# A change to a kernel

A Trainium2 kernel in Tile. Each change is traced through the code before it is run; then its result is given, and at the end why.

## The inputs

From the reference program:

~~~python
D_MODEL = 1024
BATCH = 1
SEQ = 512
DEPTH = 1
GRID_W = 64
CTX_LEN = 256
EPS = 1e-6
N_MOD = 6
SSD_HEADS = 16
SSD_HEAD_DIM = 64
SSD_INNER = SSD_HEADS * SSD_HEAD_DIM
SSD_GROUPS = 2
SSD_REP = SSD_HEADS // SSD_GROUPS
SSD_STATE = 128
SSD_CONV = 5
SSD_CHUNK = 128
SSD_XBC = SSD_INNER + 2 * SSD_GROUPS * SSD_STATE
CONV_DIM = 768
CONV_WIDTH = 31
POOL_DIM = 768
POOL_WINDOWS = (2, 4, 8, 16)
POOL_GROUPS = len(POOL_WINDOWS)
POOL_GROUP_DIM = POOL_DIM // POOL_GROUPS
POOL_OUT_DIM = D_MODEL // POOL_GROUPS
N_BRANCH = 3
FFN_HIDDEN = -(-(8 * D_MODEL) // (3 * 256)) * 256
IN_WIDTHS = (SSD_INNER, SSD_XBC, 2 * SSD_HEADS, 2 * CONV_DIM, POOL_DIM, N_BRANCH * D_MODEL)
IN_DIM = sum(IN_WIDTHS)
SPLIT_POINTS = tuple(int(v) for v in np.cumsum(IN_WIDTHS)[:-1])
kernel_name = 'hybrid_ssd_conformer_pool_dit_block'
_first_inputs = setup_inputs
~~~

The reference program's inputs, by name, type and shape:

~~~text
x: float32 [1, 512, 1024]
c: float32 [1, 1024]
ctx: float32 [1, 256, 1024]
c_ctx: float32 [1024]
w_ada: float32 [1, 1024, 6144]
b_ada: float32 [1, 6144]
norm1_g: float32 [1, 1024]
norm2_g: float32 [1, 1024]
w_in: float32 [1, 1024, 7968]
ssd_conv_w: float32 [1, 5, 1536]
ssd_conv_b: float32 [1, 1536]
ssd_a_log: float32 [1, 2, 16]
ssd_dt_bias: float32 [1, 2, 16]
ssd_d: float32 [1, 16]
ssd_norm_g: float32 [1, 1024]
ssd_w_out: float32 [1, 1024, 1024]
cv_dw_w: float32 [1, 31, 768]
cv_dw_b: float32 [1, 768]
cv_ln_g: float32 [1, 768]
cv_ln_b: float32 [1, 768]
cv_w_out: float32 [1, 768, 1024]
pool_w: float32 [1, 4, 192, 256]
pool_scale: float32 [1, 1024]
w_out: float32 [1, 1024, 1024]
ffn_w_gate: float32 [1, 1024, 2816]
ffn_w_up: float32 [1, 1024, 2816]
ffn_w_down: float32 [1, 2816, 1024]
final_g: float32 [1024]
~~~

## The kernel

This version passes the check below.

~~~python
from collections import deque
from contextlib import ExitStack
import concourse.bass as bass
import concourse.tile as tile
from concourse import mybir
from concourse._compat import with_exitstack
F32 = mybir.dt.float32
F32R = mybir.dt.float32r
AF = mybir.ActivationFunctionType
ALU = mybir.AluOpType
P = 128
T = 512
TC = 256
KT = 8
EPS = 1e-6
NFF = 22
VEC_FIELDS = [
    ("b_ada", 48),
    ("norm1_g", 8),
    ("norm2_g", 8),
    ("final_g", 8),
    ("conv_b", 12),
    ("conv_w", 60),
    ("dw_b", 6),
    ("dw_w", 186),
    ("ln_g", 6),
    ("ln_b", 6),
    ("pool_s", 8),
    ("ssd_g", 8),
    ("rowmask", 4),
]
VEC_OFF = {}
_o = 0
for _n, _w in VEC_FIELDS:
    VEC_OFF[_n] = _o
    _o += _w
NVEC = _o
@with_exitstack
def hybrid_block(ctx, tc, x, cx, cck, cc, wad0, wada, vec, prm, cst, inv, onehot, win, wdt, wcv, wpl, wso, wout, wgu, wdn, out):
    nc = tc.nc
    V = nc.vector
    S = nc.scalar
    PE = nc.tensor
    per = ctx.enter_context(tc.tile_pool(name="per", bufs=1))
    psum = ctx.enter_context(tc.tile_pool(name="psum", bufs=1, space=bass.MemoryType.PSUM))
    dram = ctx.enter_context(tc.tile_pool(name="dram", bufs=1, space=bass.MemoryType.DRAM))
    uid = [0]
    def nm(s):
        uid[0] += 1
        return f"{s}_{uid[0]}"
    def pt(pool, shape, tag, bufs, dt=F32):
        return pool.tile(shape, dt, tag=tag, name=nm(tag), bufs=bufs)
    def mmp():
        return pt(psum, [P, T], "mm", 3)
    def psp():
        return pt(psum, [P, T], "ps", 4)
    def tmp():
        return pt(per, [P, T], "tmp", 4)
    def ldt():
        return pt(per, [P, T], "ld", 3)
    vec_t = per.tile([P, NVEC], F32, tag="vec", name="vec_t")
    nc.scalar.dma_start(vec_t, vec)
    def vc(field, i, n=1):
        o = VEC_OFF[field] + i
        return vec_t[:, o : o + n]
    cst_t = per.tile([P, 5, P], F32, tag="cst", name="cst_t")
    ident, u_inc, l_inc, s_gt, s_lt = (cst_t[:, i, :] for i in range(5))
    inv_t = per.tile([P, 6, 8], F32, tag="inv", name="inv_t")
    prm_t = per.tile([P, 80], F32, tag="prm", name="prm_t")
    ones_t = {}
    for key, val in (("1024", 1.0 / 1024), ("768", 1.0 / 768), ("512", 1.0 / 512), ("1", 1.0)):
        ones_t[key] = per.tile([P, P], F32, tag="ones" + key, name="ones" + key)
        V.memset(ones_t[key], val)
    eps_t = per.tile([P, 1], F32, tag="eps", name="eps_t")
    V.memset(eps_t, EPS)
    mod_l = per.tile([P, 48], F32, tag="modl", name="mod_l")
    mod_c = per.tile([P, 16], F32, tag="modc", name="mod_c")
    m1_l = per.tile([P, 8], F32, tag="m1l", name="m1_l")
    m1_c = per.tile([P, 8], F32, tag="m1c", name="m1_c")
    m2_l = per.tile([P, 8], F32, tag="m2l", name="m2_l")
    neg = per.tile([P, 22], F32, tag="neg", name="neg")
    lng_n, ssg_n, fin_n = neg[:, 0:6], neg[:, 6:14], neg[:, 14:22]
    def load_raw(src, n):
        raw = pt(per, [P, 1024], "wr", 3)
        nc.sync.dma_start(raw[:, :n], src)
        return raw
    def load_unit(src, n=1024):
        with tc.high_priority():
            raw = load_raw(src, n)
            hi = pt(per, [P, 1024], "whi", 3, F32R)
            lo = pt(per, [P, 1024], "wlo", 3, F32R)
            S.copy(hi[:, :n], raw[:, :n])
            V.tensor_tensor(lo[:, :n], raw[:, :n], hi[:, :n], ALU.subtract)
        return hi, lo
    def split(dst_hi, dst_lo, src):
        S.copy(dst_hi, src)
        V.tensor_tensor(dst_lo, src, dst_hi, ALU.subtract)
    def mm3(o, w, col, rhs, first, last):
        hi, lo = w
        rh, rl = rhs
        PE.matmul(o, hi[:, col : col + P], rh, start=first, stop=False)
        PE.matmul(o, hi[:, col : col + P], rl, start=False, stop=False)
        PE.matmul(o, lo[:, col : col + P], rh, start=False, stop=last)
    def rnorm(ms, n, r):
        y0 = tmp()[:, :n]
        S.activation(y0, ms, AF.Abs_reciprocal_sqrt, bias=eps_t)
        a = tmp()[:, :n]
        V.tensor_tensor(a, y0, y0, ALU.mult)
        V.scalar_tensor_tensor(a, ms, EPS, a, ALU.add, ALU.mult)
        V.scalar_tensor_tensor(r, a, 3.0, y0, ALU.subtract, ALU.mult)
    def ada(idx, sil, dst, di, src):
        raw = load_raw(src, 1024)
        V.tensor_tensor_reduce(
            raw, raw, sil, 1.0, vc("b_ada", idx), ALU.mult, ALU.add, dst[:, di : di + 1]
        )
    def mod_scale(dst, t, scale_col, g_col):
        V.scalar_tensor_tensor(dst[:, t : t + 1], scale_col, 1.0, g_col, ALU.add, ALU.mult)
        V.tensor_scalar(dst[:, t : t + 1], dst[:, t : t + 1], -0.5, None, ALU.mult)
    def sq_acc(acc, src, first, n):
        if first:
            S.activation(acc[:, :n], src, AF.Square)
        else:
            q = tmp()[:, :n]
            S.activation(q, src, AF.Square)
            V.tensor_tensor(acc[:, :n], acc[:, :n], q, ALU.add)
    ph1 = ExitStack()
    f1 = ph1.enter_context(tc.tile_pool(name="f1", bufs=1))
    def slot_a():
        return pt(f1, [P, 4, T], "A", 2)
    def slot_b(dt=F32R):
        return pt(f1, [P, T], "B", 12, dt)
    def slot_h(shape):
        return pt(f1, shape, "H", 2)
    def slot_v(shape=None, dt=F32):
        return pt(f1, shape or [P, T], "V", 6, dt)
    def slot_x(shape):
        return pt(per, shape, "X", 1)
    hh = []
    for t in range(KT):
        hh.append((pt(per, [P, T], "hh", 8, F32R), pt(per, [P, T], "hl", 8, F32R)))
    nc.scalar.dma_start(cst_t, cst)
    cct = per.tile([P, KT, 2], F32, tag="cct", name="cct")
    nc.scalar.dma_start(cct, cck)
    xs = []
    for t in range(KT):
        xt = slot_b(F32)
        nc.scalar.dma_start(xt, x[:, t, :])
        xs.append(xt)
    S.activation(cct, cct, AF.Silu)
    nc.scalar.dma_start(inv_t, inv)
    nc.scalar.dma_start(prm_t, prm)
    V.tensor_scalar(lng_n, vc("ln_g", 0, 6), -0.5, None, ALU.mult)
    V.tensor_scalar(ssg_n, vc("ssd_g", 0, 8), -0.5, None, ALU.mult)
    V.tensor_scalar(fin_n, vc("final_g", 0, 8), -0.5, None, ALU.mult)
    def norm_sum(tiles, n):
        acc = pt(per, [P, T], "sum", 1)
        for t, xt in enumerate(tiles):
            sq_acc(acc, xt, t == 0, n)
        ms = psp()[:, :n]
        PE.matmul(ms, ones_t["1024"], acc[:, :n], start=True, stop=True)
        r = acc[:, :n]
        rnorm(ms, n, r)
        return r
    def make_h(xt, r, n, m1, s1, hi, lo):
        u = tmp()[:, :n]
        V.tensor_tensor(u, xt, r, ALU.mult)
        f = tmp()[:, :n]
        S.activation(f, u, AF.Identity, bias=s1, scale=m1)
        split(hi, lo, f)
    def ada_block(blk):
        o = psp()[0:2, :]
        for hf in range(2):
            raw = slot_a() if hf == 0 else slot_h([P, 4, T])
            nc.sync.dma_start(raw, wad0[blk, :, 4 * hf : 4 * hf + 4, :])
            for k in range(4):
                PE.matmul(o, cct[:, 4 * hf + k, :], raw[:, k, :], start=hf + k == 0, stop=hf + k == 4)
        sb = tmp()[0:2, :]
        S.copy(sb, o)
        tp = psp()
        for q in range(4):
            PE.transpose(tp[:, 2 * q : 2 * q + 2], sb[:, q * P : (q + 1) * P], ident[0:2, 0:2])
        t3 = tp[:, 0:8].rearrange("p (q c) -> p q c", c=2)
        bi = blk * 4
        V.tensor_tensor(mod_l[:, bi : bi + 4], t3[:, :, 0], vc("b_ada", bi, 4), ALU.add)
        V.tensor_tensor(mod_c[:, bi : bi + 4], t3[:, :, 1], vc("b_ada", bi, 4), ALU.add)
    r = norm_sum(xs, T)
    for half in range(2):
        ada_block(2 + half)
        ada_block(half)
        hs = slice(4 * half, 4 * half + 4)
        ss = slice(8 + 4 * half, 12 + 4 * half)
        for m1, mod in ((m1_l, mod_l), (m1_c, mod_c)):
            V.scalar_tensor_tensor(m1[:, hs], mod[:, ss], 1.0, vc("norm1_g", 4 * half, 4), ALU.add, ALU.mult)
            V.tensor_scalar(m1[:, hs], m1[:, hs], -0.5, None, ALU.mult)
        for t in range(4 * half, 4 * half + 4):
            make_h(xs[t], r, T, m1_l[:, t : t + 1], mod_l[:, t : t + 1], *hh[t])
    bg = deque()
    def add_bg(name, gen):
        bg.append((name, gen))
    def pump(us):
        while us > 0 and bg:
            try:
                us -= next(bg[0][1])
            except StopIteration:
                bg.popleft()
    def need(name):
        while any(b[0] == name for b in bg):
            pump(0.1)
    def win_tile(i):
        w = load_unit(win[i])
        o = mmp()
        for k in range(KT):
            mm3(o, w, k * P, hh[k], k == 0, k == KT - 1)
        return o
    acc_cv = [slot_a(), slot_a()]
    def acv(j):
        return acc_cv[j // 3][:, j % 3, :]
    def conv31(j, pad):
        accs = [acv(2 * j + e).rearrange("p (r w) -> p r w", w=64) for e in range(2)]
        for e in range(2):
            i = 2 * j + e
            S.activation(
                accs[e], pad[:, e, :, 0:64], AF.Identity, bias=vc("dw_b", i), scale=vc("dw_w", i * 31)
            )
        for k in range(1, 31):
            for e in range(2):
                i = 2 * j + e
                V.scalar_tensor_tensor(
                    accs[e], pad[:, e, :, k : k + 64], vc("dw_w", i * 31 + k), accs[e], ALU.mult, ALU.add
                )
            yield 1.33
    def ln_gen(res):
        mu = psp()
        for j in range(6):
            PE.matmul(mu, ones_t["768"], acv(j), start=j == 0, stop=j == 5)
        acc = pt(per, [P, T], "sum", 1)
        for j in range(6):
            V.tensor_tensor(acv(j), acv(j), mu, ALU.subtract)
            sq_acc(acc, acv(j), j == 0, T)
            yield 1.2
        var = psp()
        PE.matmul(var, ones_t["768"], acc, start=True, stop=True)
        r = acc
        rnorm(var, T, r)
        yield 1.9
        for j in range(6):
            V.tensor_tensor(acv(j), acv(j), r, ALU.mult)
            S.activation(acv(j), acv(j), AF.Silu, bias=vc("ln_b", j), scale=lng_n[:, j : j + 1])
            hi, lo = slot_b(), slot_b()
            split(hi, lo, acv(j))
            res.append((hi, lo))
            yield 1.2
    iw = 0
    for j in range(3):
        pad = slot_h([P, 2, 8, 94])
        nc.gpsimd.memset(pad[:, :, :, 0:15], 0.0)
        nc.gpsimd.memset(pad[:, :, :, 79:94], 0.0)
        for e in range(2):
            ob = win_tile(iw)
            sg = tmp()
            S.activation(sg, ob, AF.Sigmoid)
            pump(3.5)
            oa = win_tile(iw + 1)
            iw += 2
            V.tensor_tensor(
                pad[:, e, :, 15:79],
                oa.rearrange("p (r w) -> p r w", w=64),
                sg.rearrange("p (r w) -> p r w", w=64),
                ALU.mult,
            )
            pump(3.0)
        add_bg("conv31", conv31(j, pad))
    cvy = []
    add_bg("ln", ln_gen(cvy))
    def pool_tile(i, o, res):
        pad = pt(per, [P, 1024], "wr", 3).rearrange("p (r w) -> p r w", w=64)
        nc.gpsimd.memset(pad[:, 0:4, :], 0.0)
        nc.gpsimd.memset(pad[:, 12:16, :], 0.0)
        u = o.rearrange("p (r w) -> p r w", w=64)
        S.copy(pad[:, 4:12, :], u)
        dst = tmp()
        d3 = dst.rearrange("p (r w) -> p r w", w=64)
        def shift_add(r0, r1, d):
            V.tensor_tensor(pad[:, r0:r1, :], pad[:, r0:r1, :], pad[:, r0 + d : r1 + d, :], ALU.add)
        def put(sl, src):
            n = sl.stop - sl.start
            V.tensor_tensor(d3[sl], src, inv_t[sl, i, :].unsqueeze(2).to_broadcast([n, 8, 64]), ALU.mult)
        full, low, high = slice(0, P), slice(0, 64), slice(64, P)
        if i == 0:
            shift_add(3, 11, 1)
            put(full, pad[:, 3:11, :])
        elif i == 1:
            shift_add(2, 12, 1)
            put(low, pad[low, 3:11, :])
            shift_add(2, 10, 2)
            put(high, pad[high, 2:10, :])
        elif i == 2:
            shift_add(2, 12, 1)
            shift_add(2, 10, 2)
            put(full, pad[:, 2:10, :])
        elif i == 5:
            shift_add(4, 8, 4)
            shift_add(4, 6, 2)
            shift_add(4, 5, 1)
            put(full, pad[:, 4:5, :].to_broadcast([P, 8, 64]))
        else:
            shift_add(0, 14, 1)
            shift_add(0, 12, 2)
            shift_add(0, 8, 4)
            if i == 3:
                put(full, pad[:, 0:8, :])
            else:
                put(low, pad[low, 0:8, :])
                put(high, pad[high, 4:5, :].to_broadcast([64, 8, 64]))
        V.tensor_tensor(d3, d3, u, ALU.subtract)
        hi, lo = slot_b(), slot_b()
        split(hi, lo, dst)
        res.append((hi, lo))
    mrg = dram.tile([P, KT, T], F32, name="mrg")
    g0d = dram.tile([P, KT, T], F32, name="g0d")
    ltd = dram.tile([2, P, T], F32, name="ltd")
    hc = []
    def ctx_gen():
        xc = slot_x([P, KT, TC])
        nc.sync.dma_start(xc, cx)
        xs_c = [xc[:, t, :] for t in range(KT)]
        r = norm_sum(xs_c, TC)
        yield 6.0
        for t in range(KT):
            h = pt(f1, [P, 2, TC], "B", 12, F32R)
            make_h(xs_c[t], r, TC, m1_c[:, t : t + 1], mod_c[:, t : t + 1], h[:, 0, :], h[:, 1, :])
            hc.append((h[:, 0, :], h[:, 1, :]))
            yield 1.3
    plp = []
    for half in range(2):
        for i in range(3 * half, 3 * half + 3):
            o = win_tile(iw)
            iw += 1
            pool_tile(i, o, plp)
            pump(0.5)
        if half == 0:
            add_bg("ctx", ctx_gen())
            bg.rotate(1)
        pw = load_unit(wpl[half])
        for m in range(4 * half, 4 * half + 4):
            o = win_tile(iw)
            iw += 1
            sg = tmp()
            S.activation(sg, o, AF.Sigmoid)
            g = m // 2
            oy = mmp()
            for q, kt in enumerate(((0, 1), (1, 2), (3, 4), (4, 5))[g]):
                col = ((g % 2) * 2 + q) * 256 + (m % 2) * P
                mm3(oy, pw, col, plp[kt], q == 0, q == 1)
            gp = tmp()
            V.scalar_tensor_tensor(gp, oy, vc("pool_s", m), sg, ALU.mult, ALU.mult)
            nc.sync.dma_start(mrg[:, m, :], gp)
            pump(4.0)
    need("ctx")
    w = load_unit(wdt)
    o = mmp()
    oc = psp()
    for k in range(KT):
        mm3(o, w, k * P, hh[k], k == 0, k == KT - 1)
    for k in range(KT):
        mm3(oc[:, :TC], w, k * P, hc[k], k == 0, k == KT - 1)
    dts = f1.tile([P, 6, 32], F32, tag="dts", name="dts")
    dte = f1.tile([P, 14, 32], F32, tag="dte", name="dte")
    wdec = f1.tile([P, 6, 32], F32, tag="wdec", name="wdec")
    dta = f1.tile([P, 6, 32], F32, tag="dta", name="dta")
    ea = f1.tile([P, 32], F32, tag="ea", name="ea")
    lt = [f1.tile([P, T], F32R, tag=f"lt{d}", name=f"lt{d}") for d in range(2)]
    rt = f1.tile([P, T], F32R, tag="rt", name="rt")
    rs = f1.tile([P, T], F32, tag="rs", name="rs")
    nc.sync.dma_start(rs, onehot)
    dtr = tmp()
    S.copy(dtr[0:32, :], o[0:32, :])
    dtrc = tmp()
    S.copy(dtrc[0:32, :TC], oc[0:32, :TC])
    pst = psp()
    for z in range(6):
        src = dtr[0:32, z * P : (z + 1) * P] if z < 4 else dtrc[0:32, (z - 4) * P : (z - 3) * P]
        PE.transpose(pst[:, z * 32 : (z + 1) * 32], src, ident[0:32, 0:32])
    def dt_gen():
        n = 192
        v = slot_v()[:, :n]
        V.tensor_tensor(
            v.rearrange("p (z c) -> p z c", c=32),
            pst[:, :n].rearrange("p (z c) -> p z c", c=32),
            prm_t[:, 0:32].unsqueeze(1).to_broadcast([P, 6, 32]),
            ALU.add,
        )
        e = slot_v()[:, :n]
        S.activation(e, v, AF.Abs)
        S.activation(e, e, AF.Exp, scale=-1.0)
        q = slot_v()[:, :n]
        V.tensor_scalar(q, e, 2.0, None, ALU.add)
        V.reciprocal(q, q)
        V.tensor_tensor(e, e, q, ALU.mult)
        yield 2.5
        t2 = slot_v()[:, :n]
        V.tensor_tensor(t2, e, e, ALU.mult)
        V.tensor_scalar(q, t2, 1.0 / 19, None, ALU.mult)
        for c in (17, 15, 13, 11, 9, 7, 5, 3):
            V.scalar_tensor_tensor(q, q, 1.0 / c, t2, ALU.add, ALU.mult)
        V.scalar_tensor_tensor(q, q, 1.0, e, ALU.add, ALU.mult)
        V.tensor_scalar(v, v, 0.0, None, ALU.max)
        dflat = dts.rearrange("p z c -> p (z c)")
        V.scalar_tensor_tensor(dflat, q, 2.0, v, ALU.mult, ALU.add)
        yield 4.0
        S.activation(ea, prm_t[:, 32:64], AF.Exp)
        a = dta
        V.scalar_tensor_tensor(a, dts, -1.0, ea.unsqueeze(1).to_broadcast([P, 6, 32]), ALU.mult, ALU.mult)
        pc = psp()
        p3 = pc[:, :448].rearrange("p (z c) -> p z c", c=32)
        for d, (inc, st) in enumerate(((u_inc, s_gt), (l_inc, s_lt))):
            hs = slice(16 * d, 16 * d + 16)
            PE.matmul(p3[:, 0:4, hs], inc, a[:, 0:4, hs], start=True, stop=True)
            PE.matmul(p3[:, 4:8, hs], st, a[:, 0:4, hs], start=True, stop=True)
            far = 0 if d == 0 else 1
            near = 1 - far
            PE.matmul(p3[:, 8 + near, hs], st, a[:, 4 + near, hs], start=True, stop=True)
            PE.matmul(p3[:, 8 + far, hs], st, a[:, 4 + far, hs], start=True, stop=False)
            PE.matmul(p3[:, 8 + far, hs], ones_t["1"], a[:, 4 + near, hs], start=False, stop=True)
        PE.matmul(p3[:, 10:14, :], ones_t["1"], a[:, 0:4, :], start=True, stop=True)
        S.activation(dte.rearrange("p z c -> p (z c)"), pc[:, :448], AF.Exp)
        V.tensor_tensor(wdec, dts, dte[:, 4:10, :], ALU.mult)
        yield 1.0
        for d, inc in enumerate((u_inc, l_inc)):
            ap = slot_v([P, 4, P])
            V.memset(ap, 0.0)
            a5 = a[:, 0:4, 16 * d : 16 * d + 16].rearrange("p z (u j) -> p z u j", j=4)
            ap5 = ap.rearrange("p z (u j) -> p z u j", j=32)
            for z in range(4):
                V.tensor_copy(ap5[:, z, :, 0:4], a5[:, z])
                V.tensor_copy(ap5[:, z, :, 4:8], a5[:, z])
            pl = psp()
            for z in range(4):
                PE.matmul(pl[:, z * P : (z + 1) * P], ap[:, z, :], inc, start=True, stop=True)
            hi = slot_v(dt=F32R)
            lo = slot_v(dt=F32R)
            S.copy(hi, pl)
            V.tensor_tensor(lo, pl, hi, ALU.subtract)
            hm = tmp()
            S.activation(hm, hi, AF.Identity, bias=vc("rowmask", 2 + d), scale=vc("rowmask", 0))
            V.scalar_tensor_tensor(lt[d], lo, vc("rowmask", 1), hm, ALU.mult, ALU.add)
            nc.sync.dma_start(ltd[d], lt[d].bitcast(F32))
            yield 4.0
    for _ in dt_gen():
        pass
    bt = f1.tile([P, 2, T], F32, tag="bt", name="bt")
    ct = f1.tile([P, 2, T], F32, tag="ct", name="ct")
    btok = f1.tile([P, 4, 2, P], F32, tag="btok", name="btok")
    btokc = f1.tile([P, 2, 2, P], F32, tag="btokc", name="btokc")
    state = {}
    def conv5(i, pads, dsts):
        accs = []
        for pad, n in pads:
            a = slot_v()[:, :n] if n == T else state["cacc"]
            S.activation(a, pad[:, 0:n], AF.Identity, bias=vc("conv_b", i), scale=vc("conv_w", i * 5))
            accs.append(a)
        for k in range(1, 5):
            for (pad, n), a in zip(pads, accs):
                V.scalar_tensor_tensor(a, pad[:, k : k + n], vc("conv_w", i * 5 + k), a, ALU.mult, ALU.add)
            yield 1.1
        for (pad, n), a, d in zip(pads, accs, dsts):
            S.activation(d if d is not None else a, a, AF.Silu)
        return_vals = accs
        state["acc", i] = return_vals
    def xbc_gen(i, pads):
        if i in (8, 9):
            g = i - 8
            yield from conv5(i, pads, [bt[:, g, :], None])
            bc = state.pop(("acc", i))[1]
            tp = psp()
            for z in range(4):
                PE.transpose(tp[:, z * P : (z + 1) * P], bt[:, g, z * P : (z + 1) * P], ident)
            S.copy(btok[:, :, g, :], tp.rearrange("p (z n) -> p z n", n=P))
            tp = psp()
            for z in range(2):
                PE.transpose(tp[:, z * P : (z + 1) * P], bc[:, z * P : (z + 1) * P], ident)
            S.copy(btokc[:, :, g, :], tp[:, :TC].rearrange("p (z n) -> p z n", n=P))
            yield 0.2
        elif i >= 10:
            yield from conv5(i, pads, [ct[:, i - 10, :]])
        else:
            yield from conv5(i, pads, [None, None])
            a, ac = state.pop(("acc", i))
            tp = psp()
            for z in range(4):
                PE.transpose(tp[:, z * P : (z + 1) * P], a[:, z * P : (z + 1) * P], ident)
            S.copy(state["xtok"][:, :, i * P : (i + 1) * P], tp.rearrange("p (z n) -> p z n", n=P))
            tpc = psp()
            for z in range(2):
                PE.transpose(tpc[:, z * P : (z + 1) * P], ac[:, z * P : (z + 1) * P], ident)
            xw = slot_v([P, 2, 2, P])
            for d in range(2):
                V.tensor_tensor(
                    xw[:, d, :, :].rearrange("p z (h c) -> p z h c", c=64),
                    tpc[:, :TC].rearrange("p (z h c) -> p z h c", h=2, c=64),
                    wdec[:, 4:6, 16 * d + 2 * i : 16 * d + 2 * i + 2].unsqueeze(3).to_broadcast([P, 2, 2, 64]),
                    ALU.mult,
                )
            st = psp()
            for d in range(2):
                for z in range(2):
                    PE.matmul(
                        st[:, d * P : (d + 1) * P], btokc[:, z, i // 4, :], xw[:, d, z, :], start=z == 0, stop=z == 1
                    )
            S.copy(state["pinit"][:, :, i * P : (i + 1) * P], st[:, :TC].rearrange("p (d n) -> p d n", n=P))
            yield 1.0
    state["xtok"] = slot_x([P, 4, 1024])
    state["pinit"] = None
    for i in (8, 9, 10, 11, 0, 1, 2, 3, 4, 5, 6, 7):
        lat = i >= 10
        w = load_unit(win[iw])
        iw += 1
        o = mmp()
        for k in range(KT):
            mm3(o, w, k * P, hh[k], k == 0, k == KT - 1)
        pad = slot_v([P, 516])
        V.memset(pad[:, 0:2], 0.0)
        V.memset(pad[:, 514:516], 0.0)
        S.copy(pad[:, 2:514], o)
        pads = [(pad, T)]
        if not lat:
            oc = psp()
            for k in range(KT):
                mm3(oc[:, :TC], w, k * P, hc[k], k == 0, k == KT - 1)
            padc = slot_v([P, 516])
            state["cacc"] = padc[:, 260:516]
            padc = padc[:, 0:260]
            V.memset(padc[:, 0:2], 0.0)
            V.memset(padc[:, 258:260], 0.0)
            S.copy(padc[:, 2:258], oc[:, :TC])
            pads.append((padc, TC))
        if state["pinit"] is None and i == 0:
            need("conv31")
            state["pinit"] = slot_h([P, 2, 1024])
        for _ in xbc_gen(i, pads):
            pass
        pump(1.0)
    need("ln")
    sz = [None, None]
    def z_tile(g, t):
        if sz[g] is None:
            sz[g] = slot_a()
        i = z0 + g * 4 + t
        o = win_tile(i)
        S.activation(sz[g][:, t, :], o, AF.Silu)
    def g0_tile(m):
        o = win_tile(g00 + m)
        sg = tmp()
        S.activation(sg, o, AF.Sigmoid)
        nc.sync.dma_start(g0d[:, m, :], sg)
    def g1_tile(m):
        mr = ldt()
        nc.sync.dma_start(mr, mrg[:, m, :])
        o = win_tile(g10 + m)
        sg = tmp()
        S.activation(sg, o, AF.Sigmoid)
        w = load_unit(wcv[m], 768)
        oy = mmp()
        for k in range(6):
            mm3(oy, w, k * P, cvy[k], k == 0, k == 5)
        V.tensor_tensor(sg, oy, sg, ALU.mult)
        V.tensor_tensor(mr, sg, mr, ALU.add)
        nc.sync.dma_start(mrg[:, m, :], mr)
    g10 = iw
    z0 = iw + 8
    g00 = iw + 16
    y_hl = []
    def ssd_gen(g):
        xtok = state["xtok"]
        pinit = state["pinit"]
        gs = slice(g * 512, (g + 1) * 512)
        prun = slot_h([P, 4, 512])
        def h3(ap):
            return ap.rearrange("p (h c) -> p h c", c=64)
        def bc(ap):
            return ap.unsqueeze(2).to_broadcast([P, 8, 64])
        def heads(d):
            return slice(16 * d + 8 * g, 16 * d + 8 * g + 8)
        def step(d, z, src, dst):
            xw = slot_v()
            V.tensor_tensor(h3(xw), h3(xtok[:, z, gs]), bc(wdec[:, z, heads(d)]), ALU.mult)
            sp = psp()
            PE.matmul(sp, btok[:, z, g, :], xw, start=True, stop=True)
            V.tensor_tensor(h3(dst), h3(src), bc(dte[:, 10 + z, heads(d)]), ALU.mult)
            V.tensor_tensor(dst, dst, sp, ALU.add)
        pb = {3: pinit[:, 1, gs]}
        for z in (3, 2, 1):
            pb[z - 1] = prun[:, z - 1, :]
            step(1, z, pb[z], pb[z - 1])
            yield 1.9
        pf = pinit[:, 0, gs]
        for z in range(4):
            zs = slice(z * P, (z + 1) * P)
            cb = psp()
            PE.matmul(cb[:, :P], bt[:, g, zs], ct[:, g, zs], start=True, stop=True)
            cbm = pt(f1, [P, 2, P], "cbm", 2)
            V.tensor_tensor(cbm[:, 0, :], cb[:, :P], u_inc, ALU.mult)
            V.tensor_tensor(cbm[:, 1, :], cb[:, :P], l_inc, ALU.mult)
            v = slot_v()
            yo = psp()
            PE.matmul(yo, ct[:, g, zs], pf, start=True, stop=True)
            V.tensor_tensor(h3(v), h3(yo), bc(dte[:, z, heads(0)]), ALU.mult)
            v2 = slot_v()
            yo = psp()
            PE.matmul(yo, ct[:, g, zs], pb[z], start=True, stop=True)
            V.tensor_tensor(h3(v2), h3(yo), bc(dte[:, z, heads(1)]), ALU.mult)
            V.tensor_tensor(v, v, v2, ALU.add)
            yield 2.2
            xd = slot_v()
            for h in range(8):
                S.activation(
                    xd[:, h * 64 : (h + 1) * 64],
                    xtok[:, z, g * 512 + h * 64 : g * 512 + (h + 1) * 64],
                    AF.Identity,
                    scale=prm_t[:, 64 + 8 * g + h : 65 + 8 * g + h],
                )
            V.tensor_tensor(v, v, xd, ALU.add)
            if z < 3:
                dst = prun[:, 3, :] if z % 2 == 0 else pinit[:, 0, gs]
                step(0, z, pf, dst)
                pf = dst
            yield 2.5
            for d in range(2):
                for uu in (2 * g, 2 * g + 1):
                    r0 = 32 * uu + 8 + 2 * d
                    nc.sync.dma_start(
                        rs[r0 : r0 + 2, :].rearrange("i (j l) -> i j l", l=P),
                        ltd[d, 32 * uu : 32 * uu + 8, zs].rearrange("(i j) l -> i j l", i=2),
                    )
            hs = slice(64 * g, 64 * g + 64)
            S.copy(rt[hs, :], rs[hs, :])
            y = pt(psum, [P, 4, P], "y", 1)
            for u in range(2):
                uu = 2 * g + u
                pd = []
                for d in range(2):
                    rows = slice(32 * uu, 32 * uu + 32)
                    dp = psp()
                    PE.matmul(dp, lt[d][rows, zs], rt[rows, :], start=True, stop=True)
                    pd.append(dp)
                eb = slot_v()
                S.copy(eb, pd[1])
                V.tensor_tensor(eb, pd[0], eb, ALU.min)
                S.activation(eb, eb, AF.Exp)
                gt = slot_v()
                for j in range(4):
                    h = 8 * g + 4 * u + j
                    js = slice(j * P, (j + 1) * P)
                    S.activation(gt[:, js], cbm[:, 1, :], AF.Identity, scale=dts[:, z, 16 + h : 17 + h])
                    V.scalar_tensor_tensor(
                        gt[:, js], cbm[:, 0, :], dts[:, z, h : h + 1], gt[:, js], ALU.mult, ALU.add
                    )
                V.tensor_tensor(gt, gt, eb, ALU.mult)
                for j in range(4):
                    hg = 4 * u + j
                    ps = slice(64 * (hg % 2), 64 * (hg % 2) + 64)
                    cs = slice(hg * 64, hg * 64 + 64)
                    PE.matmul(y[ps, hg // 2, :], v[:, cs], ident, start=True, stop=False)
                    PE.matmul(
                        y[ps, hg // 2, :],
                        xtok[:, z, g * 512 + hg * 64 : g * 512 + hg * 64 + 64],
                        gt[:, j * P : (j + 1) * P],
                        start=False,
                        stop=True,
                    )
                yield 2.4
            yz = sz[g][:, :, zs]
            V.tensor_tensor(yz, y, yz, ALU.mult)
            sq = slot_v([P, 4, P])
            S.activation(sq, yz, AF.Square)
            V.tensor_tensor(sq[:, 0:2, :], sq[:, 0:2, :], sq[:, 2:4, :], ALU.add)
            ms = psp()
            PE.matmul(ms[:, :P], ones_t["512"], sq[:, 0, :], start=True, stop=False)
            PE.matmul(ms[:, :P], ones_t["512"], sq[:, 1, :], start=False, stop=True)
            r = pt(f1, [P, P], "r128", 1)
            rnorm(ms[:, :P], P, r)
            V.tensor_tensor(yz, yz, r.unsqueeze(1).to_broadcast([P, 4, P]), ALU.mult)
            yield 2.4
        for t in range(4):
            hi, lo = pt(per, [P, T], "hh", 8, F32R), pt(per, [P, T], "hl", 8, F32R)
            f = sz[g][:, t, :]
            S.activation(f, f, AF.Identity, scale=ssg_n[:, 4 * g + t : 4 * g + t + 1])
            split(hi, lo, f)
            y_hl.append((hi, lo))
        yield 2.4
    for t in range(4):
        z_tile(0, t)
    add_bg("ssd0", ssd_gen(0))
    for m in range(8):
        g1_tile(m)
        pump(5.0)
    for t in range(4):
        z_tile(1, t)
        pump(4.0)
    need("ssd0")
    add_bg("ssd1", ssd_gen(1))
    for m in range(8):
        g0_tile(m)
        pump(5.0)
    need("ssd1")
    sil2 = slot_h([P, 1024])
    nc.sync.dma_start(sil2, cc[0:1, :].to_broadcast([P, 1024]))
    S.activation(sil2, sil2, AF.Silu)
    mg = []
    for m in range(8):
        mr, g0 = ldt(), ldt()
        nc.sync.dma_start(mr, mrg[:, m, :])
        nc.sync.dma_start(g0, g0d[:, m, :])
        w = load_unit(wso[m])
        o = mmp()
        for k in range(KT):
            mm3(o, w, k * P, y_hl[k], k == 0, k == KT - 1)
        V.tensor_tensor(g0, o, g0, ALU.mult)
        V.tensor_tensor(mr, g0, mr, ALU.add)
        if m < 6:
            hi, lo = slot_b(), slot_b()
        else:
            a = pt(f1, [P, 4, T], "A", 2, F32R)
            hi, lo = a[:, 0, :], a[:, 1, :]
        split(hi, lo, mr)
        mg.append((hi, lo))
        ada(16 + m, sil2, mod_l, 16 + m, wada[m])
        ada(32 + m, sil2, mod_l, 32 + m, wada[16 + m])
    x1 = slot_x([P, KT, T])
    acc = pt(per, [P, T], "sum", 1)
    for m in range(8):
        xr = ldt()
        nc.sync.dma_start(xr, x[:, m, :])
        w = load_unit(wout[m])
        o = mmp()
        for k in range(KT):
            mm3(o, w, k * P, mg[k], k == 0, k == KT - 1)
        V.scalar_tensor_tensor(x1[:, m, :], o, mod_l[:, 16 + m : 17 + m], xr, ALU.mult, ALU.add)
        sq_acc(acc, x1[:, m, :], m == 0, T)
        ada(24 + m, sil2, mod_l, 24 + m, wada[8 + m])
        mod_scale(m2_l, m, mod_l[:, 32 + m : 33 + m], vc("norm2_g", m))
        if m >= 4:
            for q in (2 * m, 2 * m + 1):
                ada(32 + q, sil2, mod_l, 32 + q, wada[16 + q])
    ph1.close()
    ms = psp()
    PE.matmul(ms, ones_t["1024"], acc, start=True, stop=True)
    r = acc
    rnorm(ms, T, r)
    f2 = ctx.enter_context(tc.tile_pool(name="f2", bufs=1))
    h2 = []
    for t in range(KT):
        hi, lo = pt(per, [P, T], "hh", 8, F32R), pt(per, [P, T], "hl", 8, F32R)
        make_h(x1[:, t, :], r, T, m2_l[:, t : t + 1], mod_l[:, 24 + t : 25 + t], hi, lo)
        h2.append((hi, lo))
    hid = []
    for i in range(NFF):
        wg = load_unit(wgu[i, :, 0:1024])
        og = mmp()
        for k in range(KT):
            mm3(og, wg, k * P, h2[k], k == 0, k == KT - 1)
        sg = tmp()
        S.activation(sg, og, AF.Silu)
        wu = load_unit(wgu[i, :, 1024:2048])
        ou = mmp()
        for k in range(KT):
            mm3(ou, wu, k * P, h2[k], k == 0, k == KT - 1)
        V.tensor_tensor(sg, ou, sg, ALU.mult)
        hi, lo = pt(f2, [P, T], "fh", NFF, F32R), pt(f2, [P, T], "fl", NFF, F32R)
        split(hi, lo, sg)
        hid.append((hi, lo))
    acc = pt(per, [P, T], "sum", 1)
    for m in range(8):
        o = mmp()
        for k0, kn in ((0, 8), (8, 8), (16, 6)):
            w = load_unit(wdn[m, :, k0 * P : (k0 + kn) * P], kn * P)
            for k in range(kn):
                mm3(o, w, k * P, hid[k0 + k], k0 + k == 0, k0 + k == NFF - 1)
        V.scalar_tensor_tensor(x1[:, m, :], o, mod_l[:, 40 + m : 41 + m], x1[:, m, :], ALU.mult, ALU.add)
        sq_acc(acc, x1[:, m, :], m == 0, T)
    ms = psp()
    PE.matmul(ms, ones_t["1024"], acc, start=True, stop=True)
    r = acc
    rnorm(ms, T, r)
    for t in range(KT):
        ot = tmp()
        V.scalar_tensor_tensor(ot, x1[:, t, :], fin_n[:, t : t + 1], r, ALU.mult, ALU.mult)
        nc.sync.dma_start(out[:, t, :], ot)
def _layout(inputs):
    import numpy as np
    f = {k: np.asarray(v) for k, v in inputs.items()}
    def ch(v):
        v = np.asarray(v).reshape(-1, P)
        return v.T
    def act(a):
        return np.ascontiguousarray(a.T.reshape(-1, P, a.shape[0]).transpose(1, 0, 2))
    def tiles(w):
        k, n = w.shape
        t = w.reshape(k // P, P, n // P, P).transpose(2, 1, 0, 3)
        return np.ascontiguousarray(t.reshape(n // P, P, k))
    d = {}
    d["x"] = act(f["x"][0])
    d["cx"] = act(f["ctx"][0])
    d["cck"] = np.ascontiguousarray(np.stack([f["c"][0], f["c_ctx"]], axis=1).reshape(KT, P, 2).transpose(1, 0, 2))
    d["wad0"] = np.ascontiguousarray(f["w_ada"][0][:, :2048].reshape(KT, P, 4, T).transpose(2, 1, 0, 3))
    d["cc"] = np.ascontiguousarray(f["c"].reshape(1, 1024))
    d["wada"] = np.ascontiguousarray(f["w_ada"][0][:, 2048:].T.reshape(32, P, 1024))
    k = np.arange(P)
    rowmask = np.zeros((P, 4), np.float32)
    rowmask[:, 0] = (k % 32) < 4
    rowmask[:, 1] = ((k % 32) >= 4) & ((k % 32) < 8)
    rowmask[:, 2] = ((k % 32) >= 8) & ((k % 32) < 10)
    rowmask[:, 3] = ((k % 32) >= 10) & ((k % 32) < 12)
    cw = f["ssd_conv_w"][0].reshape(5, 12, P).transpose(2, 1, 0).reshape(P, 60)
    dw = f["cv_dw_w"][0].reshape(31, 6, P).transpose(2, 1, 0).reshape(P, 186)
    cols = [
        ch(f["b_ada"]), ch(f["norm1_g"]), ch(f["norm2_g"]), ch(f["final_g"]), ch(f["ssd_conv_b"]), cw,
        ch(f["cv_dw_b"]), dw, ch(f["cv_ln_g"]), ch(f["cv_ln_b"]), ch(f["pool_scale"]), ch(f["ssd_norm_g"]), rowmask,
    ]
    d["vec"] = np.ascontiguousarray(np.concatenate(cols, axis=1))
    row = np.concatenate([f["ssd_dt_bias"].reshape(-1), f["ssd_a_log"].reshape(-1), f["ssd_d"].reshape(-1)])
    d["prm"] = np.ascontiguousarray(np.broadcast_to(row, (P, 80)))
    kk, ll = k[:, None], k[None, :]
    d["cst"] = np.ascontiguousarray(
        np.stack([kk == ll, kk <= ll, kk >= ll, kk > ll, kk < ll], axis=1).astype(np.float32)
    )
    pos = np.arange(8)
    inv = np.zeros((P, 6, 8), np.float32)
    for i in range(6):
        for half in range(2):
            w = (2, 4, 8, 16)[(i * P + half * 64) // 192]
            lo = w // 2
            cnt = np.clip(pos - lo + w, 0, 8) - np.clip(pos - lo, 0, 8)
            inv[half * 64 : half * 64 + 64, i, :] = np.float32(1.0) / cnt.astype(np.float32)
    d["inv"] = inv
    oh = np.zeros((P, 4, P), np.float32)
    for u in range(4):
        for j in range(4):
            oh[32 * u + j, j, :] = -1.0
            oh[32 * u + 4 + j, j, :] = -1.0
    d["onehot"] = oh.reshape(P, 512)
    wt = f["w_in"][0]
    cv = 2592
    order = []
    for i in range(6):
        order += [cv + 768 + i * P, cv + i * P]
    for half in range(2):
        order += [4128 + i * P for i in range(3 * half, 3 * half + 3)]
        order += [4896 + 2048 + i * P for i in range(4 * half, 4 * half + 4)]
    order += [1024 + i * P for i in (8, 9, 10, 11, 0, 1, 2, 3, 4, 5, 6, 7)]
    order += [4896 + 1024 + i * P for i in range(8)]
    order += [i * P for i in range(8)]
    order += [4896 + i * P for i in range(8)]
    win = np.empty((len(order), P, 1024), np.float32)
    for i, o in enumerate(order):
        win[i] = wt[:, o : o + P].reshape(8, P, P).transpose(1, 0, 2).reshape(P, 1024)
    d["win"] = win
    d["wdt"] = np.ascontiguousarray(wt[:, 2560:2688].reshape(8, P, P).transpose(1, 0, 2).reshape(P, 1024))
    d["wcv"] = tiles(f["cv_w_out"][0])
    pw = f["pool_w"][0]
    wpl = np.zeros((2, P, 4, 256), np.float32)
    for g in range(4):
        full = np.zeros((2, P, 256), np.float32)
        if g % 2 == 0:
            full.reshape(256, 256)[:192] = pw[g]
        else:
            full.reshape(256, 256)[64:] = pw[g]
        for q in range(2):
            wpl[g // 2, :, (g % 2) * 2 + q, :] = full[q]
    d["wpl"] = wpl.reshape(2, P, 1024)
    d["wso"] = tiles(f["ssd_w_out"][0])
    d["wout"] = tiles(f["w_out"][0])
    d["wgu"] = np.ascontiguousarray(np.concatenate([tiles(f["ffn_w_gate"][0]), tiles(f["ffn_w_up"][0])], axis=2))
    d["wdn"] = tiles(f["ffn_w_down"][0])
    return d
_ORDER = [
    "x", "cx", "cck", "cc", "wad0", "wada", "vec", "prm", "cst", "inv", "onehot", "win", "wdt", "wcv", "wpl", "wso", "wout", "wgu", "wdn",
]
def kernel(**inputs):
    import numpy as np
    import concourse.bacc as bacc
    from concourse.bass_utils import run_bass_kernel_spmd
    d = _layout(inputs)
    nc = bacc.Bacc("TRN2", target_bir_lowering=False, num_devices=1)
    arrays, args = {}, []
    for name in _ORDER:
        a = np.ascontiguousarray(d[name])
        arrays[f"in_{name}_dram"] = a
        args.append(
            nc.dram_tensor(f"in_{name}_dram", a.shape, mybir.dt.from_np(a.dtype), kind="ExternalInput").ap()
        )
    args.append(nc.dram_tensor("out_0_dram", (P, KT, T), F32, kind="ExternalOutput").ap())
    with tile.TileContext(nc) as tc:
        hybrid_block(tc, *args)
    r = run_bass_kernel_spmd(nc, [arrays], core_ids=[0])
    o = np.asarray(r.results[0]["out_0_dram"])
    return np.ascontiguousarray(o.transpose(2, 1, 0).reshape(1, T, 1024))
~~~

## The check

Each version is built for the chip and then run in the instruction-level simulator with its race detector on. The run must end, and the outputs must be finite and agree with the reference within bounds. A version can fail by a data race, a semaphore race, a deadlock, NaN or inf, wrong values, a read of memory that it has not written, or a refusal by the build. The simulator fills memory that was never written with NaN and refuses most reads of bytes that still belong to an earlier tile. Tile gives a tile its slot at its first write; tiles of one tag take their slots in the order in which the code first writes them, while other ready work may be reordered; a deadlock over slots is found when the kernel is built. The race detector takes semaphore waits and drains, with what follows from them, as order. Queue order serves between TensorE's matmuls and transposes, except in the row-tile case below; on another engine it does not order a compute instruction's write after an earlier compute instruction's read, whatever the distance. It also counts as data races, when nothing orders them, two engines on one PSUM bank and 32-partition quadrant, reads included; two matmuls from different row tiles of one tiling mode into one bank and quadrant; and two Pool instructions in which different Q7 cores both read or both write the same 16 partitions, the cores being counted from each operand's start partition. A wait on an engine's compute instruction covers its earlier compute instructions. Most reads of SBUF or PSUM bytes last written under another tensor's name are refused, padding included.

## Change 1, to the kernel above

~~~diff
--- before.py
+++ after.py
@@ -59,7 +59,7 @@
     def ldt():
         return pt(per, [P, T], "ld", 3)
     vec_t = per.tile([P, NVEC], F32, tag="vec", name="vec_t")
-    nc.scalar.dma_start(vec_t, vec)
+    nc.sync.dma_start(vec_t, vec)
     def vc(field, i, n=1):
         o = VEC_OFF[field] + i
         return vec_t[:, o : o + n]
@@ -85,8 +85,8 @@
         nc.sync.dma_start(raw[:, :n], src)
         return raw
     def load_unit(src, n=1024):
+        raw = load_raw(src, n)
         with tc.high_priority():
-            raw = load_raw(src, n)
             hi = pt(per, [P, 1024], "whi", 3, F32R)
             lo = pt(per, [P, 1024], "wlo", 3, F32R)
             S.copy(hi[:, :n], raw[:, :n])
@@ -138,17 +138,14 @@
     hh = []
     for t in range(KT):
         hh.append((pt(per, [P, T], "hh", 8, F32R), pt(per, [P, T], "hl", 8, F32R)))
-    nc.scalar.dma_start(cst_t, cst)
     cct = per.tile([P, KT, 2], F32, tag="cct", name="cct")
-    nc.scalar.dma_start(cct, cck)
+    nc.sync.dma_start(cct, cck)
+    S.activation(cct, cct, AF.Silu)
     xs = []
     for t in range(KT):
         xt = slot_b(F32)
-        nc.scalar.dma_start(xt, x[:, t, :])
+        nc.sync.dma_start(xt, x[:, t, :])
         xs.append(xt)
-    S.activation(cct, cct, AF.Silu)
-    nc.scalar.dma_start(inv_t, inv)
-    nc.scalar.dma_start(prm_t, prm)
     V.tensor_scalar(lng_n, vc("ln_g", 0, 6), -0.5, None, ALU.mult)
     V.tensor_scalar(ssg_n, vc("ssd_g", 0, 8), -0.5, None, ALU.mult)
     V.tensor_scalar(fin_n, vc("final_g", 0, 8), -0.5, None, ALU.mult)
@@ -167,13 +164,18 @@
         f = tmp()[:, :n]
         S.activation(f, u, AF.Identity, bias=s1, scale=m1)
         split(hi, lo, f)
-    def ada_block(blk):
+    def ada_load(i):
+        if i in (4, 5):
+            raw = xraw[:, i - 4]
+        else:
+            raw = slot_a() if i % 2 == 0 else slot_h([P, 4, T])
+        nc.sync.dma_start(raw, wad0[i])
+        return raw
+    def ada_block(blk, raws):
         o = psp()[0:2, :]
         for hf in range(2):
-            raw = slot_a() if hf == 0 else slot_h([P, 4, T])
-            nc.sync.dma_start(raw, wad0[blk, :, 4 * hf : 4 * hf + 4, :])
             for k in range(4):
-                PE.matmul(o, cct[:, 4 * hf + k, :], raw[:, k, :], start=hf + k == 0, stop=hf + k == 4)
+                PE.matmul(o, cct[:, 4 * hf + k, :], raws[hf][:, k, :], start=hf + k == 0, stop=hf + k == 4)
         sb = tmp()[0:2, :]
         S.copy(sb, o)
         tp = psp()
@@ -184,9 +186,12 @@
         V.tensor_tensor(mod_l[:, bi : bi + 4], t3[:, :, 0], vc("b_ada", bi, 4), ALU.add)
         V.tensor_tensor(mod_c[:, bi : bi + 4], t3[:, :, 1], vc("b_ada", bi, 4), ALU.add)
     r = norm_sum(xs, T)
+    xraw = slot_x([P, 2, 4, T])
     for half in range(2):
-        ada_block(2 + half)
-        ada_block(half)
+        for i, blk in enumerate((2 + half, half)):
+            ada_block(blk, [ada_load(4 * half + 2 * i + hf) for hf in range(2)])
+            if half + i == 0:
+                nc.sync.dma_start(cst_t, cst)
         hs = slice(4 * half, 4 * half + 4)
         ss = slice(8 + 4 * half, 12 + 4 * half)
         for m1, mod in ((m1_l, mod_l), (m1_c, mod_c)):
@@ -194,6 +199,10 @@
             V.tensor_scalar(m1[:, hs], m1[:, hs], -0.5, None, ALU.mult)
         for t in range(4 * half, 4 * half + 4):
             make_h(xs[t], r, T, m1_l[:, t : t + 1], mod_l[:, t : t + 1], *hh[t])
+        if half == 0:
+            pre = [load_unit(win[i]) for i in range(3)]
+    nc.sync.dma_start(inv_t, inv)
+    nc.sync.dma_start(prm_t, prm)
     bg = deque()
     def add_bg(name, gen):
         bg.append((name, gen))
@@ -207,7 +216,7 @@
         while any(b[0] == name for b in bg):
             pump(0.1)
     def win_tile(i):
-        w = load_unit(win[i])
+        w = pre.pop(0) if pre else load_unit(win[i])
         o = mmp()
         for k in range(KT):
             mm3(o, w, k * P, hh[k], k == 0, k == KT - 1)
@@ -802,7 +811,8 @@
     d["x"] = act(f["x"][0])
     d["cx"] = act(f["ctx"][0])
     d["cck"] = np.ascontiguousarray(np.stack([f["c"][0], f["c_ctx"]], axis=1).reshape(KT, P, 2).transpose(1, 0, 2))
-    d["wad0"] = np.ascontiguousarray(f["w_ada"][0][:, :2048].reshape(KT, P, 4, T).transpose(2, 1, 0, 3))
+    wa = f["w_ada"][0][:, :2048].reshape(2, 4, P, 4, T).transpose(3, 0, 2, 1, 4)
+    d["wad0"] = np.ascontiguousarray(wa[[2, 0, 3, 1]].reshape(8, P, 4, T))
     d["cc"] = np.ascontiguousarray(f["c"].reshape(1, 1024))
     d["wada"] = np.ascontiguousarray(f["w_ada"][0][:, 2048:].T.reshape(32, P, 1024))
     k = np.arange(P)
~~~

### Trace

1. The hunks, in order.
- `vec_t` load: moves from the ACT queue to the SP queue, same tile and shape.
- `load_unit`: `raw = load_raw(src, n)` leaves the high-priority block. Tags "wr", "whi" and "wlo" are touched.
- Start-up: the early `nc.scalar.dma_start(cst_t, cst)`, `inv_t` and `prm_t` loads are removed. `cct` and `x` loads go to SP, and Silu on `cct` comes sooner.
- `ada_load` and `ada_block(blk, raws)`: the weight loads become separate. Loads 4 and 5 go into `xraw`.
- Block loop: `xraw` takes tag "X", and the new `cst_t` load sits inside the loop.
- After half 0: `pre` holds three weight units. The `inv_t` and `prm_t` loads follow the loop.
- `win_tile`: consumes `pre` first.
- `_layout`: `wad0` becomes eight blocks of [128, 4, 512].

2. `vec_t`. Its first readers are `V.tensor_scalar(lng_n, vc("ln_g", 0, 6), ...)` and its neighbours, all later in the code than `nc.sync.dma_start(vec_t, vec)`. Tile derives the wait from that write. The engine issuing the DMA does not alter the dependency, so this closes.

3. `load_unit`. The raw tile is written by the DMA, then read by `S.copy(hi...)` and `V.tensor_tensor(lo...)`. Could the priority change cross slots? "wr" tiles are first written in code order, and each of 3 slots frees after its two readers. A split cannot run ahead of its own load because it reads it. No cycle appears.

4. `cct`. The DMA writes all 128 x 8 x 2 values, then `S.activation(cct, cct, AF.Silu)` follows in code, then the matmuls read it. The `xs` tiles take 8 of 12 "B" slots as before. Each is loaded before `norm_sum`.

5. Layout of `wad0`. The [1024, 2048] matrix becomes (2 hf, 4 k, 128 p, 4 blk, 512). The transpose (3, 0, 2, 1, 4) gives (blk, hf, p, k, 512). Picking `[2, 0, 3, 1]` and flattening gives entries 0,1 = block 2; 2,3 = block 0; 4,5 = block 3; 6,7 = block 1.
The loop asks for `4 * half + 2 * i + hf`. Half 0, i 0 asks for 0,1 with blk 2. Half 0, i 1 asks for 2,3 with blk 0. Half 1, i 0 asks for 4,5 with blk 3, and the last trip asks for 6,7 with blk 1. All four trips agree, and `cct[:, 4 * hf + k, :]` matches the hf-major split of the contraction.

6. Slots of the raws. Entries 0, 2, 6 take "A" (2 slots), and 1, 3, 7 take "H" (2 slots). Entry 6 reuses the slot of entry 0 after the matmuls of block 2, and entry 7 likewise. The slice `xraw[:, i - 4]` is [128, 4, 512], as the matmuls expect.
`xraw` has 2 x 4 x 512 x 4 = 16384 bytes per partition. The other "X" tiles include `[P, KT, T]`, also 16384 bytes, so the tag does not grow. The next "X" tile is `xc`, first written after `xraw` was read by block 3. The single slot passes on in order.

7. `pre`. Units 0, 1, 2 fill the three "whi" and three "wlo" slots. The calls are `win_tile(0)`, `win_tile(1)`, `win_tile(2)`, which pop in that order. `win_tile(3)` finds the list empty and loads unit 3, whose "whi" slot comes from unit 0 after its matmuls. Nothing between the prefetch and those calls asks for another "whi" tile, so half 1 cannot be starved by it.

8. `inv_t` and `prm_t`. The first reader of `inv_t` is `put` in `pool_tile`. The first reader of `prm_t` is in `dt_gen`. Both come after the loop in the code, so the moved loads precede them.

9. `cst_t`. Who writes these bytes before the first read? The only writer is now `nc.sync.dma_start(cst_t, cst)`, guarded by `if half + i == 0:`. It stands after the call `ada_block(blk, [...])` in the same trip.
The body of `ada_block` still ends with `PE.transpose(tp[:, 2 * q : 2 * q + 2], sb[:, q * P : (q + 1) * P], ident[0:2, 0:2])`, and `ident` is `cst_t[:, 0, :]`.
At half 0, i 0, blk 2, four transposes, q = 0 to 3, are traced with `ident` as operand. Only then is the load traced.
Before the change, `nc.scalar.dma_start(cst_t, cst)` stood ahead of the whole block loop.

10. Could Tile put the load ahead of those transposes? Its dependencies follow program order. A write traced after a read is a write-after-read, which makes the load wait for the reads. Moving it earlier would break that edge. Nor does another line fill the bytes: `per.tile([P, 5, P], F32, tag="cst", ...)` only declares the tile, and a tile has its slot only from its first write. So the first block's transposes address a tile with no contents.
The later three blocks would find `ident` loaded. The first fault is in block 2, whose results go into `mod_l[:, 8:12]` and `mod_c[:, 8:12]`, hence `m1_l` and everything behind it.

11. How would it surface? The identity is a real operand: the Trainium skill describes the PE transpose as a matmul with data and identity as its operands. Reading 2 x 2 unwritten elements is a read of memory never written. If it ran through, what the NaN fill did would be only a consequence.

12. Weighing. The layout, slot reuse, prefetch order and the other moved loads all close. The `cst_t` load traced after its first reader is certain on every schedule, since program order fixes it. The forecast is a failure by reading `ident` before anything has written it, with a NaN report as the less likely name for the same event.

Verdict before the run: it reads memory that it has not written, or goes out of bounds (chance of passing: 3 in 100).

### Result

The version read memory that it had not written, or went out of bounds.

~~~text
RuntimeError: Attempt to read data for sbuf tensor cst_t_65 (id: 7) accessed memory that's uninitialized
~~~

## Trying a fix

Step 9 of the trace found this fault. The message's uninitialized `cst_t_65` is the tile `cst_t`, whose slice `ident` block 2's four `PE.transpose` calls read before its only load is traced. The (id: 7) is the message's own label. The load has to precede the call that transposes, yet can still follow the first two weight loads.

~~~diff
--- before.py
+++ after.py
@@ -190,7 +190,8 @@
     for half in range(2):
         for i, blk in enumerate((2 + half, half)):
-            ada_block(blk, [ada_load(4 * half + 2 * i + hf) for hf in range(2)])
+            raws = [ada_load(4 * half + 2 * i + hf) for hf in range(2)]
             if half + i == 0:
                 nc.sync.dma_start(cst_t, cst)
+            ada_block(blk, raws)
         hs = slice(4 * half, 4 * half + 4)
         ss = slice(8 + 4 * half, 12 + 4 * half)
~~~

The load of `cst_t` is now traced after raws 0 and 1 and before block 2's transposes, so each reader of `ident` gets a wait on that write. The patch adds no tile and keeps the first-write order of tags "A", "H" and "X". What remains is a second fault hidden behind the first, in the prefetch of three units or the reuse of "X" by `xraw`; both traced clean, so a pass is expected. Chance of passing: 94 in 100.

The patched version passed the check.

The run confirms that the moved load cures the fault; the patched version was not run on a chip. The patch adds only the order that block 2's transposes need and gives up no part of the change: the `cst_t` load stays on the SP queue, behind the first two weight loads and ahead of the next two. The change's other hunks passed together, and none was tested alone.

## Why change 1 failed

Under Tile, dependencies follow the order in which the code is traced, so a load traced after a read waits for that read and cannot feed it. Before the change, the load stood ahead of the whole block loop.

A chip would be harmed too (not run there). The TensorE page of the Trainium skill gives a PE transpose as a matmul with the identity as an operand, so leftover SBUF bytes would corrupt block 2's columns, `mod_l[:, 8:12]` and `mod_c[:, 8:12]`.

The trace in hindsight. The forecast was right. Step 9 decided it, by asking who writes `cst_t` before the first block reads `ident`; step 10 closed the way out. Recounted: four transposes, a 2 x 2 slice of `ident`, block order 2, 0, 3, 1, and 16384 bytes for `xraw` all hold. One detail of step 9 is wrong, without effect on the forecast: the body of `ada_block` does not end with the transposes, since two `V.tensor_tensor` adds into `mod_l` and `mod_c` follow them. The result settles step 11's doubt between an uninitialized read and NaN: the read itself was refused. The patched version keeps the other hunks, so the layout, slot reuse, `pre` order and moved loads of steps 2 to 8 stand in a version that passes in the simulator.

To carry over. When a change moves a tile's only load later in the code, look through everything traced before the new place, the bodies of called helpers included, for a read of that tile or of a slice named from it. Under Tile a load traced after the read waits for the read and cannot feed it.
